# A change to a kernel

A Trainium2 kernel in raw Bass. Each change is traced through the code before it is run; then its result is given, and at the end why.

## The inputs

From the reference program:

~~~python
D_MODEL = 1024
BATCH = 1
SEQ = 1024
DEPTH = 1
DEC_BATCH = 8
DEC_SEQ = 4
PAST_LEN = 4096
PAGE_SIZE = 128
N_HEADS = 8
HEAD_DIM = 64
N_KV_HEADS = 2
N_IDX_HEADS = 4
IDX_DIM = 64
CONV_DIM = 512
CONV_WIDTH = 3
D_FF = 2816
N_META = 16
TOPK_MAX = 256
TOPK_FRACTION = 4
Q_BLOCK = 128
ROPE_THETA = 500000.0
ROPE_FRACTION = 4
NORM_EPS = 1e-6
kernel_name = "dsa_shortconv_gated_hybrid_step"
_drawn_inputs = setup_inputs
def setup_inputs(seed: int = 0) -> dict:
    key = jax.random.key(seed)
    ks = jax.random.split(key, 24)
    n_pages = PAST_LEN // PAGE_SIZE
    n_used = DEC_BATCH * n_pages
    n_pool = n_used + n_used // 4
    f32 = jnp.float32
    nrm = lambda k, shp, s: jax.random.normal(k, shp, f32) * s
    page_table = jax.random.permutation(ks[0], n_pool)[:n_used].reshape(DEC_BATCH, n_pages).astype(jnp.int32)
    return {
        "x_prompt": nrm(ks[1], (BATCH, SEQ, D_MODEL), 1.0),
        "x_sample": nrm(ks[2], (DEC_BATCH, DEC_SEQ, D_MODEL), 1.0),
        "cache_k": nrm(ks[3], (DEPTH, n_pool, PAGE_SIZE, N_KV_HEADS, HEAD_DIM), 1.0),
        "cache_v": nrm(ks[4], (DEPTH, n_pool, PAGE_SIZE, N_KV_HEADS, HEAD_DIM), 1.0),
        "cache_kidx": nrm(ks[5], (DEPTH, n_pool, PAGE_SIZE, IDX_DIM), 1.0),
        "state_conv": nrm(ks[6], (DEPTH, DEC_BATCH, CONV_WIDTH - 1, CONV_DIM), 1.0),
        "state_ffn_conv": nrm(ks[7], (DEPTH, DEC_BATCH, CONV_WIDTH - 1, D_FF), 1.0),
        "page_table": page_table,
        "meta_tokens": nrm(ks[8], (N_META, D_MODEL), 1.0),
        "w_in": nrm(ks[9], (DEPTH, D_MODEL, _proj_width()), D_MODEL ** -0.5),
        "w_pa": nrm(ks[10], (DEPTH, N_HEADS * HEAD_DIM, D_MODEL), (N_HEADS * HEAD_DIM) ** -0.5),
        "w_pb": nrm(ks[11], (DEPTH, CONV_DIM, D_MODEL), CONV_DIM ** -0.5),
        "w_o": nrm(ks[12], (DEPTH, D_MODEL, D_MODEL), D_MODEL ** -0.5),
        "conv_w": nrm(ks[13], (DEPTH, CONV_WIDTH, CONV_DIM), CONV_WIDTH ** -0.5),
        "norm1": 1.0 + nrm(ks[14], (DEPTH, D_MODEL), 0.01),
        "norm2": 1.0 + nrm(ks[15], (DEPTH, D_MODEL), 0.01),
        "ffn_up": nrm(ks[16], (DEPTH, D_MODEL, 2 * D_FF), D_MODEL ** -0.5),
        "ffn_conv_w": nrm(ks[17], (DEPTH, CONV_WIDTH, D_FF), CONV_WIDTH ** -0.5),
        "ffn_down": nrm(ks[18], (DEPTH, D_FF, D_MODEL), D_FF ** -0.5),
        "norm_final": 1.0 + nrm(ks[19], (D_MODEL,), 0.01),
    }
def setup_inputs(seed=0):
    import zlib
    import numpy as np
    out = dict(_drawn_inputs(seed))
    spreads = {}
    factors = {'norm1': 4.08,
     'norm2': 32.346,
     'norm_final': 32.218,
     'cache_k': 4.153,
     'cache_v': 4.668,
     'cache_kidx': 4.337}
    for name, (base, spread) in spreads.items():
        noise = np.random.default_rng([zlib.crc32(name.encode()), seed]).standard_normal(out[name].shape)
        drawn = base * np.exp(spread * noise) if base else spread * noise
        out[name] = __import__('jax').numpy.asarray(drawn.astype(out[name].dtype))
    for name, factor in factors.items():
        out[name] = (out[name] * factor).astype(out[name].dtype)
    return out
~~~

## The kernel

This version passes the check below. Parts that the changes do not touch are left out, as marked.

~~~python
import numpy as np
import concourse.bass as bass
from concourse import mybir
from collections import namedtuple
from contextlib import ExitStack
F32 = mybir.dt.float32
F32R = mybir.dt.float32r
BF16 = mybir.dt.bfloat16
U8 = mybir.dt.uint8
I32 = mybir.dt.int32
U32 = mybir.dt.uint32
ACT = mybir.ActivationFunctionType
# ... lines 13 to 15 left out
SEQ = 1024
META = 16
TP = SEQ + META
NB, DS = 8, 4
NS = NB * DS
PAST, PAGE = 4096, 128
# ... lines 22 to 25 left out
TW = 3 * CH
KB = D // 128
H, HD, NKV, G = 8, 64, 2, 4
NIH = 4
# ... lines 30 to 36 left out
NEG = -3.0e38
BIG = 1.0e30
QC, KC, VC, QIC, KIC, WIC = 0, 512, 640, 768, 1024, 1088
CBC, CCC, CXC, GAC, GBC = 1092, 1604, 2116, 2628, 3652
PW = 4676
NT = 9
ROWS = [128] * 8 + [TOK - 1024]
QROWS = [128] * 8 + [TP - 1024]
NK = [min(128 * (i + 1), TP) for i in range(NT)]
# ... lines 46 to 52 left out
MOFF = []
# ... lines 54 to 58 left out
SQ = PAST // 4
# ... lines 60 to 65 left out
NGA = PAST // GATHER
PPG = GATHER // PAGE
GRP = 512
NGRP = PAST // GRP
# ... lines 70 to 77 left out
class Map:
    R0 = BASE
    R1 = R0 + KB * TW * 4
    W = R1 + 2 * KB * TW * 4
    C = W + 9 * 4096
# ... lines 83 to 87 left out
        self.nc, self.at, self.end = nc, at, end
# ... lines 89 to 112 left out
def after(eng, sem, n):
    if isinstance(n, int):
        if n > 0:
            eng.wait_ge(sem, n)
    else:
        eng.wait_ge(sem, n)
def chunks(n, size=512):
    return [(a, min(size, n - a)) for a in range(0, n, size)]
# ... lines 121 to 134 left out
        self.rows = c("gather_rows", [128, NB * NGA], U32)
# ... lines 136 to 159 left out
    def flat(self, bank, n, rows=128):
        return self.ps[:].rearrange("p b c -> p (b c)")[0:rows, 512 * bank:512 * bank + n]
def tri(ap):
    return ap.rearrange("p (c n) -> p c n", c=3)
def split_product(pe, core, out_set, kblocks, wh, wl, bh, bl, rows=128, before=None):
    last = None
# ... lines 166 to 176 left out
    half = HD // 8
# ... lines 178 to 226 left out
    rows = [r2(f"x_rows{s}", [128, D]) for s in range(3)]
# ... lines 228 to 241 left out
        ins = core.i
# ... lines 243 to 351 left out
        last = pe.matmul(core.flat(7, 16, ROWS[t])[:, t:t + 1], total[:, 128 * t:128 * t + ROWS[t]],
                         core.c["ones"][:, 0:1], start=True, stop=True)
# ... lines 354 to 359 left out
def norm_stage(nc, core, which, name, ahead, total=None):
# ... lines 361 to 365 left out
    diagonal, scaled, hi, lo_even, lo_odd = sem("diagonal"), sem("scaled"), sem("hi"), sem("lo_even"), sem("lo_odd")
# ... lines 367 to 419 left out
    def __init__(self, core, sem, free, start=0):
        self.core, self.free, self.start = core, free, start
# ... lines 422 to 426 left out
        for (a, b, m), src in pieces:
            dst = self.core.wr[slot][:, a:b].rearrange("p (k m) -> p k m", m=m)
            sp.dma_start(dst, src).then_inc(self.arrived[slot], 16)
    def hi(self, act, n, slot, arrived, used, width=1024):
        act.wait_ge(self.arrived[slot], arrived)
        after(act, used, self.free(n))
        act.activation(self.core.wh[slot][:, 0:width], self.core.wr[slot][:, 0:width], ACT.Copy)\
            .then_inc(self.hi_done, 1)
    def lo(self, eng, n, slot, width=1024):
# ... lines 436 to 439 left out
        core = self.core
# ... lines 441 to 451 left out
        for n, (_, pieces) in enumerate(self.loads):
# ... lines 453 to 455 left out
    def hi(self, act, n):
        if n < len(self.loads):
            self.w.hi(act, n, n, 16 * len(self.loads[n][1]), None, self.loads[n][0])
# ... lines 459 to 506 left out
        self.mask = c("mask", [128, MW], BF16)
        self.smask = c("sample_mask", [128, SSW], BF16)
        self.qs = c("q_samples", [128, NB, 32])
        self.vh = c("v_hi", [128, NT, 128], F32R)
        self.vl = c("v_lo", [128, NT, 128], F32R)
# ... lines 512 to 515 left out
        self.row = [d(f"row{u}", [128, TW + 2]) for u in range(6)]
# ... lines 517 to 531 left out
        self.raw = [self.raw_qkv[:, u, 0:TW] for u in range(2 + G)]
# ... lines 533 to 540 left out
        self.kqh, self.kql = ([t[:, u, 0:TW] for u in range(1 + G)] for t in (self.kq_hi, self.kq_lo))
# ... lines 542 to 547 left out
        qb = QB0 + i
# ... lines 549 to 553 left out
        at = [Map.W + 3 * 4096 + size * x for x in range(12)]
# ... lines 555 to 557 left out
        self.core = core
        self.src = core.i["cache_kidx"].rearrange("a n (s q) d -> (a n s) (q d)", q=RUN)
# ... lines 560 to 566 left out
        at = (4 * sg + b4) * NGA + q
# ... lines 568 to 574 left out
    raw = [nc.alloc_sbuf_tensor_at(f"raw{u}", [128, TW], F32, offset=Map.R0 + 3 * 4320 + u * 4320) for u in range(3)]
# ... lines 576 to 579 left out
    kqh = [r(f"index_hi{u}", [128, TW], F32R) for u in range(2)]
    kql = [r(f"index_lo{u}", [128, TW], F32R) for u in range(2)]
# ... lines 582 to 589 left out
        scored, relued, summed, masked = sem("scored"), sem("relued"), sem("summed"), sem("masked")
        swapped, hi, lo, doubled = sem("swapped"), sem("hi"), sem("lo"), sem("doubled")
# ... lines 592 to 763 left out
def sample_index_stage(nc, core, hd, ahead):
# ... lines 765 to 772 left out
    with ExitStack() as ctx:
# ... lines 774 to 787 left out
        with nc.Block() as block:
            @block.sync
            def _(sp):
                n, at = QROWS[NT - 1], SOFF[NT - 1]
                for c in range(PACK):
                    for twice in range(2):
                        row = NS * c + n * twice
# ... lines 795 to 798 left out
            def _(pool):
# ... lines 800 to 809 left out
            def _(pe):
# ... lines 811 to 841 left out
            def _(act):
# ... lines 843 to 854 left out
            def _(dve):
                dve.memset(hd.ss[0:96, SQ:SSW], NEG)
                for rnd in range(rounds + 1):
# ... lines 858 to 861 left out
                    if rnd and rnd % 2 == 0:
                        q = rnd // 2 - 1
                        dve.wait_ge(summed, q + 1)
                        dst = hd.ss[32 * q:32 * q + 32, 0:SQ].rearrange("t (p j a) -> t a j p", j=pairs, a=2)
                        sums = core.flat(6, 1024)[32 * q:32 * q + 32, :].rearrange("t (a j p) -> t a j p", a=2, j=pairs)
# ... lines 867 to 872 left out
class Search:
    LINKS = 5 + NSEL - 2
    def __init__(self, core, hd, dve, own, counted, folded):
        self.core, self.hd, self.dve = core, hd, dve
        self.own, self.counted, self.folded = own, counted, folded
        self.at = 0
    def link(self, ins):
        ins.then_inc(self.own, 1)
        self.at = self.at + 1
    def sync(self):
        self.dve.wait_ge(self.own, self.at)
    def count(self, value, nth):
        hd = self.hd
        for x, i in enumerate([NSEL - 1, NSEL - 2, *range(NSEL - 2)]):
# ... lines 887 to 891 left out
            ins = self.dve.tensor_scalar(hd.junk[x % 2][:, 0:part.shape[1]], part, value(i), None,
# ... lines 893 to 898 left out
        hd, last = self.hd, NSEL - 2
# ... lines 900 to 905 left out
        hd, dve = self.hd, self.dve
# ... lines 907 to 929 left out
        hd = self.hd
# ... lines 931 to 934 left out
        hd = self.hd
# ... lines 936 to 946 left out
def gate_stage(nc, core, hd, w):
# ... lines 948 to 961 left out
    with ExitStack() as ctx:
        sem = Sems(nc, ctx, "gt")
        ready, free_a, free_d = sem("acc_ready"), sem("acc_free_a"), sem("acc_free_d")
        own, counted, folded = sem("own"), sem("counted"), sem("folded")
# ... lines 966 to 976 left out
        stored, zeroed, hi, v_hi = sem("stored"), sem("zeroed"), sem("hi"), sem("v_hi")
# ... lines 978 to 982 left out
        first = [CCC, CXC, CBC]
# ... lines 984 to 989 left out
        def masks(dve, find, turn):
# ... lines 991 to 1004 left out
            def places(i):
# ... lines 1006 to 1009 left out
                width = hd.part(i).shape[1]
# ... lines 1011 to 1014 left out
            for i in MASKS:
                part, kth = hd.part(i), kthf[:, i:i + 1]
                e, s = places(i)
                width = part.shape[1]
# ... lines 1019 to 1037 left out
        with nc.Block() as block:
            @block.sync
            def _(sp):
# ... lines 1041 to 1052 left out
                for m in range(2 + G):
# ... lines 1054 to 1058 left out
                    dst = core.wr[n % 3][:].rearrange("p (k v d) -> p k v d", k=KB, v=NKV)
# ... lines 1060 to 1090 left out
            def _(pe):
# ... lines 1092 to 1127 left out
                def rotate(u):
                    src, dst = of_rope(u)
# ... lines 1130 to 1181 left out
            def _(act):
# ... lines 1183 to 1193 left out
                with act.Fori(0, pairs) as i:
                    for part in range(6):
# ... lines 1196 to 1205 left out
                        row = act.snap(2 * i + jj)
# ... lines 1207 to 1214 left out
                def scale(x):
# ... lines 1216 to 1227 left out
                for m in range(third):
# ... lines 1229 to 1234 left out
                    act.mul(tri(hd.raw[m]), core.acc(n % 2), 1.0 if m < 2 else SM).then_inc(free_a, 1)
# ... lines 1236 to 1253 left out
                for u in range(1 + G):
                    act.wait_ge(*((roped, u + 1) if u < G else (roped_last, 1)))
                    act.activation(hd.kqh[u][:], of_rope(u)[0], ACT.Copy, scale=1.0 if u else -1.0).then_inc(hi, 1)
                    if u == 2:
                        scale(7)
                        act.wait_ge(short_stored, 16 * PACK * (G // 2))
                        for rows, tiles in v_parts:
                            ins = act.activation(hd.vh[rows, tiles, :], hd.v[rows, tiles, :], ACT.Copy)
                        ins.then_inc(v_hi, 1)
            @block.gpsimd
            def _(pool):
# ... lines 1265 to 1287 left out
                pool.memset(hd.mask[:, 0:MOFF[QB0]], 0.0).then_inc(causal, 1)
# ... lines 1289 to 1294 left out
                for x in range(1 + G):
# ... lines 1296 to 1298 left out
                    if x < G:
                        pool.wait_ge(sined, x + 1)
                        pool.wait_ge(cosined, x + 1)
                        pool.tensor_tensor(head, head, hd.sined[:], ALU.add).then_inc(roped, 1)
# ... lines 1303 to 1311 left out
            def _(dve):
                find = Search(core, hd, dve, own, counted, folded)
                find.start()
                steps = 1
# ... lines 1316 to 1369 left out
                def low(u):
                    dve.wait_ge(hi, u + 1)
# ... lines 1372 to 1385 left out
                dve.tensor_tensor(head, head, hd.sined[:], ALU.add).then_inc(roped_last, 1)
# ... lines 1387 to 1390 left out
                for v in range(NKV):
                    half = slice(64 * v, 64 * v + 64)
                    for g in range(G):
                        at = 16 * v + 4 * g
                        dve.tensor_copy(hd.qs[half, :, at:at + 4],
                                        hd.raw_qkv[half, 2 + g, TP:TOK].rearrange("p (b t) -> p b t", t=DS))
def attention_stage(nc, core, hd, ahead, block):
# ... lines 1398 to 1407 stand in the diff
    inv = behind("inverse_sums_wide", [128, G, NKV, 64])
    last_q = [behind(f"last_queries{x}", [128, G, 16], F32R) for x in range(2)]
    r0 = At(nc, Map.R0, Map.R0 + G * TW * 4)
    r2 = At(nc, Map.R2, Map.R2 + 4 * TW * 4 + 4 * TP)
# ... lines 1412 to 1419 left out
    got.append(r1("gathered_kv7", [128, RUN * 128]))
    freed = At(nc, (Map.C + 4 * CONSTS["cos"][0] + 31) // 32 * 32, Map.C + 4 * CONST_W)
    pt_at = freed.at
    kt = freed("keys_turned", [128, 4, GRP])
    pt = [nc.alloc_sbuf_tensor_at(f"sample_probs_turned{x}", [128, 4, 128], F32, offset=pt_at + 2048 * x) for x in range(2)]
    def turned_buffers(name, at, size, tiles, n):
# ... lines 1426 to 1435 stand in the diff
    EXP, PARTS_E = 25, 4
# ... lines 1437 to 1443 stand in the diff
    inverted, spread, normed, packed, own = (
        sem("inverted"), sem("spread"), sem("normed"), sem("packed"), sem("own"))
    padded, split_hi, split_lo = sem("padded"), sem("split_hi"), sem("split_lo")
    gathered = [sem(f"gathered{x}") for x in range(8)]
    keys_turned, kt_a, kt_d, s_logits, s_kept = (
        sem("keys_turned"), sem("kt_a"), sem("kt_d"), sem("sample_logits"), sem("sample_kept"))
    topped, s_exped, s_summed, s_inverted = (
        sem("sample_topped"), sem("sample_exped"), sem("sample_summed"), sem("sample_inverted"))
# ... lines 1452 to 1477 stand in the diff
        src = core.flat(4, len(heads) * len(tiles) * n, rows)\
# ... lines 1479 to 1490 stand in the diff
    for t in range(STEPS):
        upto = [int(2 * ITEMS * sum(weight[:x]) / sum(weight) + 1e-6) for x in (t, t + 1)]
        order = place_order[len(pieces(max(t - 1, 0)))]
        per_place = [sum(1 for x in range(upto[1] - upto[0]) if order[x % PARTS] == part) for part in range(PARTS)]
        for part in range(PARTS):
            due.append(due[-1] + per_place[part])
# ... lines 1497 to 1504 stand in the diff
    def diagonal(sg, v):
        p = slice(64 * v, 64 * v + 64)
        src = core.flat(6, 128)[p, :].rearrange("p (b v g t) -> p v g b t", b=4, v=NKV, g=G)[:, v]
        a = TP + 16 * sg
        return raw[p, :, a:a + 16].rearrange("p g (b t) -> p g b t", t=DS), src
    @block.sync
    def _(sp):
        sp.wait_ge(valued, FREED)
        ahead.fetch(sp)
    @block.tensor
    def _(pe):
# ... lines 1516 to 1522 stand in the diff
                    last = pe.transpose(core.flat(4, 512, rows)[:, a:a + n],
                                        probs[2 * (s % 2) + v][0:n, 128 * k:128 * k + rows], ident[0:n, 0:n])
# ... lines 1525 to 1542 stand in the diff
            n = rows_of(s)
            p_hi, p_lo, _ = buffers_of(s)
# ... lines 1545 to 1568 stand in the diff
            last.then_inc(spread, 1)
        def sample_item(y):
            sg, x = divmod(y, ITEMS)
            if x == 0:
                after(pe, s_result, sg)
# ... lines 1574 to 1580 left out
            elif x < 25:
                r, what = divmod(x - 1, 3)
                done = 2 * (NGRP * sg + r)
                if what < 2:
                    m = 8 * sg + r // 2
                    if what == 0:
                        pe.wait_ge(s_kept, (NGRP + 1) * sg + r + 1)
# ... lines 1588 to 1608 left out
            elif VT0 <= x < ITEMS - 1:
# ... lines 1610 to 1622 left out
                else:
                    out = core.flat(7, 128)
                    pe.wait_ge(p_copied, done + 1)
                    if grp < NGRP:
# ... lines 1627 to 1629 left out
                        for s in range(4):
                            for b4 in range(4):
                                last = pe.matmul(out[32 * b4:32 * b4 + 32, :], pt[grp % 2][:, s, 32 * b4:32 * b4 + 32],
                                                 got[4 * (m % 2) + b4][:, half(grp, s)],
# ... lines 1634 to 1636 left out
                    last.then_inc(s_valued, 1)
            elif x == ITEMS - 1:
                pe.wait_ge(o_copied, sg + 1)
                pe.transpose(core.flat(6, 128), o_sb[:], ident).then_inc(o_turned, 1)
        for t in range(STEPS + 2):
# ... lines 1642 to 1649 stand in the diff
                score(t)
            if t == STEPS + 1:
                spread_inverses(NT - 1, 2)
# ... lines 1653 to 1664 left out
    def _(act):
        def high(s, x):
            act.wait_ge(t_copied, count[s] + x + 1)
# ... lines 1668 to 1685 stand in the diff
            if 0 < x < 25:
                r, what = divmod(x - 1, 3)
                if what < 2:
                    act.wait_ge(keys_turned, 2 * (NGRP * sg + r) + what + 1)
                    act.wait_ge(s_logits, (NGRP + 1) * sg + r + 1)
                    act.activation(kt[:, 2 * what, :], core.flat(6, 512), ACT.Copy).then_inc(kt_a, 1)
            elif EXP <= x < EXP + PARTS_E:
# ... lines 1693 to 1697 left out
            elif VT0 <= x < ITEMS - 1:
                grp, what = divmod(x - VT0, 2)
                done = (NGRP + 1) * sg + grp
                if what == 0:
                    act.wait_ge(p_turned, done + 1)
                    if grp >= 2:
                        act.wait_ge(s_valued, done - 1)
# ... lines 1705 to 1709 left out
                elif grp == NGRP:
                    act.wait_ge(s_valued, done + 1)
                    act.wait_ge(s_inverted, sg + 1)
                    after(act, o_turned, sg)
                    act.activation(o_sb[:], core.flat(7, 128), ACT.Copy, scale=sinv[:, sg:sg + 1]).then_inc(o_copied, 1)
            elif x == ITEMS - 1:
                act.wait_ge(o_turned, sg + 1)
                for v in range(NKV):
                    dst, src = diagonal(sg, v)
                    ins = act.activation(dst, src, ACT.Copy)
                ins.then_inc(s_result, 1)
        act.activation(last_q[0][:], hd.kq_hi[:, 1:1 + G, 128 * LASTQ:TP], ACT.Copy).then_inc(packed, 1)
        for t in range(STEPS + 2):
            s = t - 1
            if 0 <= s < STEPS:
                high(s, 0)
# ... lines 1726 to 1737 stand in the diff
                evict(t - 2)
            for x in range(1, PARTS - 1):
                if 0 <= s < STEPS and x < len(pieces(s)):
                    high(s, x)
                if x == 1 and t >= 2 and late(t - 2):
                    evict(t - 2)
                for y in items(t, x + 1):
                    sample_item(y)
# ... lines 1746 to 1762 stand in the diff
    def _(pool):
        def gather(m, b4):
            sg, y = divmod(m, 8)
# ... lines 1766 to 1771 left out
        def gathers(y):
# ... lines 1773 to 1775 left out
            if 0 < x < 25 and what == 1 and r % 2:
                m = 8 * sg + r // 2 + 2
                pool.wait_ge(keys_turned, 2 * (NGRP * sg + r) + 2)
                for b4 in range(4):
                    gather(m, b4)
            if VT0 <= x and half_of == 1 and grp < NGRP and grp % 2 and 8 * sg + grp // 2 + 6 < 16:
                m = 8 * sg + 4 + grp // 2 + 2
                pool.wait_ge(s_valued, (NGRP + 1) * sg + grp + 1)
# ... lines 1784 to 1787 left out
                gather(m, b4)
        pool.memset(raw[:, :, TOK:TW], 0.0).then_inc(padded, 1)
        for t in range(STEPS + 2):
# ... lines 1791 to 1799 stand in the diff
            pool.wait_ge(gathered[slot], 16 * 8)
    @block.vector
    def _(dve):
        def copy(s, x):
            dve.wait_ge(turned, count[s] + x + 1)
            after(dve, valued, max(s - 1, 0))
            src, _, _, p_raw = piece(s, x)
            dve.tensor_copy(p_raw, src).then_inc(t_copied, 1)
        def low(s, x):
            dve.wait_ge(hi, count[s] + x + 1)
            _, p_hi, p_lo, p_raw = piece(s, x)
            dve.tensor_tensor(p_lo, p_raw, p_hi.bitcast(F32), ALU.subtract).then_inc(lo, 1)
# ... lines 1812 to 1820 stand in the diff
            dve.tensor_copy(inv[0:n, 0:heads, :, :], one_over[0:n, mine].rearrange("p (g v) -> p g v", v=NKV)
                            .unsqueeze(3).broadcast_to([n, heads, NKV, 64])).then_inc(inverted, 1)
        def norm(b, bank):
            n = rows_of(end_of(b)) if b else QROWS[LASTQ]
            dve.wait_ge(spread, b + 1)
            dve.wait_ge(evicted, end_of(b) + 1)
            mine = raw[:, :, columns(b)]
            dve.tensor_tensor(mine, mine, core.flat(bank, G * n).rearrange("p (g q) -> p g q", g=G), ALU.mult)\
                .then_inc(normed, 1)
        def sample_item(y):
            sg, x = divmod(y, ITEMS)
            if x == 0:
                dve.wait_ge(s_logits, (NGRP + 1) * sg + 1)
                dve.tensor_scalar(sp_[:, PAST:PAST + NS], core.flat(6, NS), 1.0, NEG, ALU.mult, ALU.max,
                                  accum_out=tops[:, NGRP:NGRP + 1]).then_inc(s_kept, 1)
            elif x < 25:
                r, what = divmod(x - 1, 3)
                if what < 2:
                    dve.wait_ge(keys_turned, 2 * (NGRP * sg + r) + what + 1)
                    dve.wait_ge(s_logits, (NGRP + 1) * sg + r + 1)
                    dve.tensor_copy(kt[:, 2 * what + 1, :], core.flat(7, 512)).then_inc(kt_d, 1)
                else:
                    dve.wait_ge(s_logits, (NGRP + 1) * sg + r + 2)
                    dve.tensor_scalar(sp_[:, GRP * r:GRP * r + GRP], core.flat(6, 512), 1.0, NEG, ALU.mult, ALU.max,
                                      accum_out=tops[:, r:r + 1]).then_inc(s_kept, 1)
            elif x == EXP:
                dve.wait_ge(s_kept, (NGRP + 1) * (sg + 1))
                dve.tensor_reduce(stop_[:, sg:sg + 1], tops[:], AX.X, ALU.max, negate=True).then_inc(topped, 1)
            elif x == VT0:
                dve.wait_ge(s_exped, PARTS_E * (sg + 1))
                dve.tensor_reduce(ssum[:, sg:sg + 1], ssum4[:, PARTS_E * sg:PARTS_E * (sg + 1)], AX.X, ALU.add)\
# ... lines 1852 to 1854 left out
        last_cols = slice(128 * LASTQ, TP)
        dve.tensor_copy(last_q[1][:], hd.kq_lo[:, 1:1 + G, last_cols]).then_inc(packed, 1)
        for t in range(STEPS + 2):
# ... lines 1858 to 1879 stand in the diff
                if 0 <= s < STEPS and x < len(pieces(s)):
                    copy(s, x)
                if 0 <= s < STEPS and x - 1 < len(pieces(s)):
# ... lines 1883 to 1885 left out
            if 0 <= s < STEPS and len(pieces(s)) == PARTS - 1:
                low(s, PARTS - 2)
            if block_ended(t, 1) >= 0:
                invert(block_ended(t, 1))
            if SPLIT < t <= SPLIT + G:
                g = t - SPLIT - 1
                dve.wait_ge(split_hi, g + 1)
                dve.tensor_tensor(core.rl[:, g, EARLY], raw[:, g, EARLY], core.rh[:, g, EARLY].bitcast(F32),
                                  ALU.subtract).then_inc(split_lo, 1)
            if t == STEPS + 1:
                dve.wait_ge(split_hi, G + 1)
# ... lines 1897 to 1907 stand in the diff
    sa = [r2(f"sig_a_in{s}", [128, TW]) for s in range(2)]
    mb = [r2(f"mix_b_in{s}", [128, TW]) for s in range(2)]
    part = [r2(f"gated{s}", [128, TW]) for s in range(2)]
    mixed = [r2(f"mixed{s}", [128, TW]) for s in range(2)]
    EARLY = 5
# ... lines 1913 to 1916 left out
        at = g2 if k < EARLY else g1
# ... lines 1918 to 1934 left out
    rows = [last2(f"y_rows{x}", [128, D]) for x in range(5)]
# ... lines 1936 to 1971 left out
    def _(sp):
# ... lines 1973 to 1980 left out
        sp.wait_ge(attention.s_valued, attention.sample_values)
        fetch_d(1, 1)
        for n in range(3, loads):
            if n < PA:
                sp.wait_ge(wm.lo_done, n - 2)
                for (parts, cols, m), src in pa_pieces(core, n):
                    dst = core.wr[n % 3][parts, cols].rearrange("p (g m) -> p g m", m=m)
                    sp.dma_start(dst, src).then_inc(wm.arrived[n % 3], 16)
# ... lines 1989 to 1998 left out
        def later(p, first=False, last=False):
# ... lines 2000 to 2017 left out
        later(0, first=True)
        with sp.Fori(1, L) as p_:
            later(p_)
        later(L, last=True)
# ... lines 2022 to 2034 left out
        for x in range(5):
            sp.wait_ge(stored[x], 16 * sum(parts[x::5]))
        sp.wait_ge(states_stored, 32)
    @block.tensor
    def _(pe):
        pe.wait_ge(attention.split_lo, attention.splits)
        for t in range(2 * KB):
            if t < KB:
# ... lines 2043 to 2045 left out
                split_product(pe, core, t % 2, G,
                              lambda k: core.wh[n % 3][:, 256 * k + at:256 * k + at + 128],
                              lambda k: core.wl[n % 3][:, 256 * k + at:256 * k + at + 128],
                              lambda k: core.rh[:, k, :], lambda k: core.rl[:, k, :]).then_inc(ready, 1)
            else:
# ... lines 2051 to 2053 left out
                wm.product(pe, n, n % 3, t % 2,
                           before=(lambda k: pe.wait_ge(mix_lo, k + 1)) if t == KB else None).then_inc(ready, 1)
# ... lines 2056 to 2067 left out
        def project(slot, done, before=None):
            split_product(pe, core, slot, KB,
                          lambda k: core.wh[slot][:, 128 * k:128 * k + 128],
                          lambda k: core.wl[slot][:, 128 * k:128 * k + 128],
                          lambda k: gh[k][:], lambda k: gl[k][:], before=before).then_inc(done, 1)
# ... lines 2073 to 2154 left out
    def _(act):
# ... lines 2156 to 2272 left out
    def _(pool):
# ... lines 2274 to 2344 left out
    def _(dve):
# ... lines 2346 to 2402 left out
        def convolve(j):
            us = u[:, TP:TOK].rearrange("p (b t) -> p b t", t=DS)
            new = p[:, 2 + TP:2 + TOK].rearrange("p (b t) -> p b t", t=DS)
            first = isinstance(j, int) and j == 0
# ... lines 2407 to 2410 left out
            row = states[:, bass.ds(j, 1), :]
# ... lines 2412 to 2425 left out
        def add(p_, before=None):
# ... lines 2427 to 2459 left out
        add(L, before=lambda k: add_up(k, y_sq, y_total))
# ... lines 2461 to 2484 left out
def program(nc, ins, outs):
    core = Core(nc, ins, outs)
    core.hd = Heads(nc)
    hd = core.hd
    def first():
        ix = index_ahead(nc, core)
        gt = gate_ahead(nc, core)
        core.index_keys = IndexKeys(nc, core, hd)
# ... lines 2493 to 2503 left out
def kernel(x_prompt, x_sample, cache_k, cache_v, cache_kidx, state_conv, state_ffn_conv, page_table,
# ... lines 2505 to 2514 left out
    ins = {name: nc.dram_tensor(f"in_{name}", list(a.shape), I32 if name == "page_table" else F32,
# ... lines 2516 to 2521 left out
~~~

## The check

Each version is built for the chip and then run in the instruction-level simulator with its race detector on. The run must end, and the outputs must be finite and agree with the reference within bounds. A version can fail by a data race, a semaphore race, a deadlock, NaN or inf, wrong values, a read of memory that it has not written, or a refusal by the build. The simulator fills memory that was never written with NaN and refuses most reads of bytes that still belong to an earlier tile.

## Change 1, to the kernel above

~~~diff
--- before.py
+++ after.py
@@ -1398,10 +1398,15 @@
     core.rh = nc.alloc_sbuf_tensor_at("attention_hi", [128, G, TW], F32R, offset=Map.R0)
     core.rl = nc.alloc_sbuf_tensor_at("attention_lo", [128, G, TW], F32R, offset=Map.R0 + G * TW * 4)
     raw = nc.alloc_sbuf_tensor_at("attention", [128, G, TW], F32, offset=Map.R0 + G * TW * 4)
-    LASTQ, STEPS = NT - 1, 1 + G * (NT - 1)
+    LASTQ, SHORT = NT - 1, 2
+    steps = [(LASTQ, (0,))] + [(qb, (g,)) for qb in range(LASTQ - 1, SHORT - 1, -1) for g in range(G)]
+    steps += [(1, (0, 1)), (1, (2, 3)), (0, tuple(range(G)))]
+    STEPS, LONG = len(steps), 1 + G * (LASTQ - SHORT)
+    before = [sum(len(heads) for _, heads in steps[:x]) for x in range(STEPS + 1)]
+    PAIRS = before[STEPS]
     r1 = At(nc, Map.R1, Map.R1 + 22528)
     probs = [r1(f"probs{x}", [128, TP]) for x in range(4)]
-    top, sums, one_over = (r1(name, [128, 2 * STEPS]) for name in ("row_min", "sums", "inverse_sums"))
+    top, sums, one_over = (r1(name, [128, 2 * PAIRS]) for name in ("row_min", "sums", "inverse_sums"))
     tops, stop_, ssum4, ssum, sinv = (r1(n, [128, w]) for n, w in (
         ("sample_maxima", NGRP + 1), ("sample_top", 2), ("sample_part_sums", 8), ("sample_sums", 2), ("sample_inverse", 2)))
     behind = At(nc, Map.R1 + 22528 + 2 * (1 + G) * 4320, Map.W)
@@ -1426,10 +1431,9 @@
         shape = [128, tiles, NKV, n]
         return [tuple(nc.alloc_sbuf_tensor_at(f"{name}{what}{x}", shape, kind, offset=at + size * (2 * x + half))
                       for what, half, kind in (("_hi", 0, F32R), ("_lo", 1, F32R), ("", 1, F32))) for x in range(2)]
-    SHORT = 2
     last_buffers = turned_buffers("last_turned", Map.W, 9216, NT, G * 16)
     buffers = turned_buffers("probs_turned", Map.W, 9216, NT - 1, 128)
-    short_buffers = turned_buffers("short_turned", Map.C - 8192, 2048, SHORT, 128)
+    short_buffers = turned_buffers("short_turned", Map.C - 16384, 4096, G, 128)
     keys = core.i["cache_k"].rearrange("a n (s q) v d -> (a n s) (q v d)", q=RUN)
     values_ = core.i["cache_v"].rearrange("a n (s q) v d -> (a n s) (q v d)", q=RUN)
     ident, place = core.c["ident"], core.place[:]
@@ -1437,7 +1441,7 @@
     VT0 = EXP + PARTS_E + 1
     ITEMS = VT0 + 2 * (NGRP + 1) + 1
     PARTS = 5
-    FREED = 1 + G * (LASTQ - SHORT)
+    FREED = LONG
     sem = Sems(nc, None, "at")
     logits, masked, exped, turned, t_copied = sem("logits"), sem("masked"), sem("exped"), sem("turned"), sem("t_copied")
     hi, lo, valued, evicted = sem("hi"), sem("lo"), sem("valued"), sem("evicted")
@@ -1452,26 +1456,33 @@
     p_turned, p_copied, s_valued, o_copied, o_turned, s_result = (
         sem("p_turned"), sem("p_copied"), sem("s_valued"), sem("o_copied"), sem("o_turned"), sem("s_result"))
     def block_of(s):
-        return LASTQ if s == 0 else LASTQ - 1 - (s - 1) // G
+        return steps[s][0]
     def rows_of(s):
         return G * QROWS[LASTQ] if s == 0 else 128
     def end_of(b):
-        return G * b
+        return max(x for x, (qb, _) in enumerate(steps) if qb == LASTQ - b)
+    def width_of(s):
+        return NK[steps[s][0]] * len(steps[s][1])
+    def stats(s):
+        qb, heads = steps[s]
+        return [(m, slice(NK[qb] * m, NK[qb] * m + NK[qb]), 2 * (before[s] + m)) for m in range(len(heads))]
+    def values_bank(m):
+        return (5, 3)[m // 2]
     def first_bank(s, v):
         return (5 if s == 0 else 2) * v
     def pieces(s):
         qb = block_of(s)
         if qb == LASTQ:
             return [((0,), range(8), 128), ((1,), range(8), 128), ((0, 1), range(8, 9), QROWS[LASTQ])]
-        if qb < 2:
-            return [((0, 1), range(qb + 1), 128)]
+        if qb < SHORT:
+            return [((v,), range(G), 128) for v in range(NKV)]
         runs = [range(0, qb + 1)] if qb < 4 else [range(0, 4), range(4, qb + 1)]
         return [((v,), run, 128) for v in range(NKV) for run in runs]
     count = [0]
     for s in range(STEPS):
         count.append(count[-1] + len(pieces(s)))
     def buffers_of(s):
-        return (last_buffers if s == 0 else buffers if block_of(s) >= SHORT else short_buffers)[s % 2]
+        return (last_buffers if s == 0 else buffers if s < LONG else short_buffers)[s % 2]
     def piece(s, x):
         heads, tiles, rows = pieces(s)[x]
         n, v = rows_of(s), slice(heads[0], heads[-1] + 1)
@@ -1479,12 +1490,13 @@
             .rearrange("p (k v n) -> p k v n", v=len(heads), n=n)
         return (src, *(t[0:rows, tiles[0]:tiles[-1] + 1, v, :] for t in buffers_of(s)))
     def block_ended(t, lag):
-        return (t - lag) // G if 0 <= t - lag < STEPS and (t - lag) % G == 0 else -1
+        ends = [end_of(b) for b in range(NT)]
+        return ends.index(t - lag) if t - lag in ends else -1
     def columns(b):
         qb = LASTQ - b
         return slice(128 * qb, 128 * qb + QROWS[qb])
-    weight = [3.6 - 0.15 * block_of(t) for t in range(STEPS)]
-    FIRST_ITEM, LAST_ITEM = 2, 31
+    weight = [3.6 - 0.15 * qb for qb, _ in steps]
+    FIRST_ITEM, LAST_ITEM = 2, STEPS - 1
     weight = [w if FIRST_ITEM <= t < LAST_ITEM else 0 for t, w in enumerate(weight)]
     place_order = {1: (0, 2, 1, 3, 4), 2: (2, 0, 1, 3, 4), 3: (3, 1, 4, 0, 2), 4: (3, 4, 1, 0, 2)}
     due = [0]
@@ -1497,8 +1509,9 @@
     def items(t, part):
         at = PARTS * t + part
         return range(due[at], due[at + 1]) if t < STEPS else range(0)
-    SPLIT = STEPS - 4
-    EARLY, NEXT, OWN = slice(128 * SHORT, TP), slice(128, 128 * SHORT), slice(TP, TW)
+    SPLIT = STEPS - G + 1
+    EARLY, NEXT, OWN = slice(128 * (SHORT + 1), TP), slice(128 * SHORT, 128 * (SHORT + 1)), slice(TP, TW)
+    SECOND = slice(128, 128 * SHORT)
     def half(r, s):
         a = 128 * (4 * (r % 2) + s)
         return slice(a, a + 128)
@@ -1516,7 +1529,7 @@
         def turn(s, x):
             heads, tiles, rows = pieces(s)[x]
             n, a = rows_of(s), 0
-            pe.wait_ge(exped, 2 * s + heads[-1] + 1)
+            pe.wait_ge(exped, 2 * before[s + 1] - NKV + heads[-1] + 1)
             after(pe, t_copied, count[s] + x)
             for k in tiles:
                 for v in heads:
@@ -1525,18 +1538,21 @@
                     a += n
             last.then_inc(turned, 1)
         def score(s):
-            qb = block_of(s)
+            qb, heads = steps[s]
             n, q = rows_of(s), slice(128 * qb, 128 * qb + QROWS[qb])
-            after(pe, masked, 2 * s)
+            after(pe, masked, 2 * before[s])
             if s == 0:
                 pe.wait_ge(packed, 2)
-            for a, width in chunks(NK[qb]):
-                for x, (half, ks) in enumerate(((0, hd.kqh), (0, hd.kql), (1, hd.kqh))):
-                    for v in range(NKV):
-                        p = slice(64 * v, 64 * v + 64)
-                        mine = last_q[half][p, :, :].rearrange("p g q -> p (g q)") if s == 0 else                                 (hd.kqh, hd.kql)[half][1 + (s - 1) % G][p, q]
-                        last = pe.matmul(core.flat(first_bank(s, v), NK[qb], n)[:, a:a + width], mine,
-                                         ks[0][p, a:a + width], start=(x == 0), stop=(x == 2))
+            for m, g in enumerate(heads):
+                for a, width in chunks(NK[qb]):
+                    at = NK[qb] * m + a
+                    for x, (half, ks) in enumerate(((0, hd.kqh), (0, hd.kql), (1, hd.kqh))):
+                        for v in range(NKV):
+                            p = slice(64 * v, 64 * v + 64)
+                            mine = last_q[half][p, :, :].rearrange("p g q -> p (g q)") if s == 0 else \
+                                (hd.kqh, hd.kql)[half][1 + g][p, q]
+                            last = pe.matmul(core.flat(first_bank(s, v), width_of(s), n)[:, at:at + width], mine,
+                                             ks[0][p, a:a + width], start=(x == 0), stop=(x == 2))
             last.then_inc(logits, 1)
         def values(s, part):
             qb = block_of(s)
@@ -1545,24 +1561,27 @@
             if part == 0:
                 pe.wait_ge(lo, count[s + 1])
                 after(pe, evicted, s)
-                if s and (s - 1) % G == 0:
+                if s <= LONG and s and (s - 1) % G == 0:
                     pe.wait_ge(normed, (s - 1) // G + 1)
-            cut = qb + 1 if qb < 2 else (qb + 1) // 2
-            for k in range(cut) if part == 0 else range(cut, qb + 1):
-                rows = min(128, NK[qb] - 128 * k)
-                for x, (a, b) in enumerate(((hd.vh, p_hi), (hd.vh, p_lo), (hd.vl, p_hi))):
-                    last = pe.matmul(core.flat(5, NKV * n).rearrange("p (v n) -> p v n", v=NKV),
-                                     a[0:rows, k, :], b[0:rows, k, :, :], start=(k == 0 and x == 0),
-                                     stop=(k == qb and x == 2))
-                if k == qb:
-                    last.then_inc(valued, 1)
+            cut = qb + 1 if qb < SHORT else (qb + 1) // 2
+            tiles = range(cut) if part == 0 else range(cut, qb + 1)
+            for m in range(len(steps[s][1])):
+                out = core.flat(values_bank(m) , 512)[:, NKV * n * (m % 2):NKV * n * (m % 2 + 1)]
+                for k in tiles:
+                    rows, tile = min(128, NK[qb] - 128 * k), (qb + 1) * m + k
+                    for x, (a, b) in enumerate(((hd.vh, p_hi), (hd.vh, p_lo), (hd.vl, p_hi))):
+                        last = pe.matmul(out.rearrange("p (v n) -> p v n", v=NKV),
+                                         a[0:rows, k, :], b[0:rows, tile, :, :], start=(k == 0 and x == 0),
+                                         stop=(k == qb and x == 2))
+            if qb in tiles:
+                last.then_inc(valued, 1)
         def spread_inverses(b, bank):
             n = rows_of(end_of(b))
             pe.wait_ge(inverted, b + 1)
             if bank == 5:
                 pe.wait_ge(evicted, end_of(b) + 1)
             else:
-                pe.wait_ge(masked, 2 * STEPS)
+                pe.wait_ge(masked, 2 * PAIRS)
             for g in range(G if b else 1):
                 last = pe.transpose(core.flat(bank, 512)[:, n * g:n * g + n],
                                     inv[0:n, g, :, :].rearrange("p v d -> p (v d)"), ident[0:n, 0:n])
@@ -1642,8 +1661,10 @@
             s = t - 1
             if 0 <= s < STEPS:
                 turn(s, 0)
-                if block_ended(t, 3) >= 0:
+                if 0 <= block_ended(t, 3) < NT - SHORT:
                     spread_inverses(block_ended(t, 3), 5)
+            if t == STEPS:
+                spread_inverses(NT - SHORT, 1)
             for y in items(t, 0):
                 sample_item(y)
             if t < STEPS:
@@ -1668,18 +1689,21 @@
             _, p_hi, _, p_raw = piece(s, x)
             act.activation(p_hi, p_raw, ACT.Copy).then_inc(hi, 1)
         def late(s):
-            return block_of(s) >= 2
+            return block_of(s) >= SHORT
         def evict(s):
             qb, n = block_of(s), rows_of(s)
             act.wait_ge(valued, s + 1)
+            heads = steps[s][1]
             for v in range(NKV):
                 p = slice(64 * v, 64 * v + 64)
-                src = core.flat(5, NKV * n)[p, n * v:n * v + n]
-                if s == 0:
-                    dst, src = raw[p, :, columns(0)], src.rearrange("p (g q) -> p g q", g=G)
-                else:
-                    dst = raw[p, (s - 1) % G, 128 * qb:128 * qb + n]
-                ins = act.activation(dst, src, ACT.Copy)
+                for m in range(0, len(heads), 2):
+                    some = heads[m:m + 2]
+                    src = core.flat(values_bank(m), NKV * n * len(some))[p, :].rearrange("p (m v n) -> p m v n", v=NKV, n=n)
+                    if s == 0:
+                        dst, src = raw[p, :, columns(0)], src[:, 0, v, :].rearrange("p (g q) -> p g q", g=G)
+                    else:
+                        dst, src = raw[p, some[0]:some[-1] + 1, 128 * qb:128 * qb + n], src[:, :, v, :]
+                    ins = act.activation(dst, src, ACT.Copy)
             ins.then_inc(evicted, 1)
         def sample_item(y):
             sg, x = divmod(y, ITEMS)
@@ -1726,12 +1750,13 @@
             for y in items(t, 0):
                 sample_item(y)
             if t < STEPS:
-                n, k = rows_of(t), NK[block_of(t)]
-                for v in range(NKV):
-                    row, x = probs[2 * (t % 2) + v][0:n, 0:k], 2 * t + v
-                    act.wait_ge(masked, x + 1)
-                    act.activation(row, row, ACT.Exp, scale=-1.0, bias=top[0:n, x:x + 1],
-                                   accum_out=sums[0:n, x:x + 1]).then_inc(exped, 1)
+                n = rows_of(t)
+                for _, cols, first in stats(t):
+                    for v in range(NKV):
+                        row, x = probs[2 * (t % 2) + v][0:n, cols], first + v
+                        act.wait_ge(masked, x + 1)
+                        act.activation(row, row, ACT.Exp, scale=-1.0, bias=top[0:n, x:x + 1],
+                                       accum_out=sums[0:n, x:x + 1]).then_inc(exped, 1)
             for y in items(t, 1):
                 sample_item(y)
             if t >= 2 and not late(t - 2):
@@ -1746,17 +1771,21 @@
             if SPLIT <= t < SPLIT + G:
                 g = t - SPLIT
                 if g == 0:
-                    act.wait_ge(normed, NT - SHORT)
-                else:
-                    ahead.hi(act, g - 1)
+                    act.wait_ge(normed, NT - SHORT - 1)
+                    act.wait_ge(s_valued, 2 * (NGRP + 1) - 3)
+                elif g > 1:
+                    ahead.hi(act, g - 2)
                 act.activation(core.rh[:, g, EARLY], raw[:, g, EARLY], ACT.Copy).then_inc(split_hi, 1)
             if t == STEPS:
-                act.wait_ge(normed, NT - 1)
+                ahead.hi(act, 2)
+                act.wait_ge(normed, NT - SHORT)
                 act.wait_ge(s_valued, 2 * (NGRP + 1))
                 act.wait_ge(s_result, 2)
                 act.wait_ge(padded, 1)
                 act.activation(core.rh[:, :, NEXT], raw[:, :, NEXT], ACT.Copy)
                 act.activation(core.rh[:, :, OWN], raw[:, :, OWN], ACT.Copy).then_inc(split_hi, 1)
+        act.wait_ge(normed, NT - 1)
+        act.activation(core.rh[:, :, SECOND], raw[:, :, SECOND], ACT.Copy).then_inc(split_hi, 1)
         act.wait_ge(normed, NT)
         act.activation(core.rh[:, :, 0:128], raw[:, :, 0:128], ACT.Copy).then_inc(split_hi, 1)
     @block.gpsimd
@@ -1791,9 +1820,9 @@
             for x in range(PARTS):
                 for y in items(t, x):
                     gathers(y)
+        pool.wait_ge(valued, STEPS - 1)
         ahead.lo(pool, 0)
-        pool.wait_ge(valued, STEPS)
-        pool.wait_ge(split_lo, G + 2)
+        pool.wait_ge(split_lo, G + 3)
         for n in range(1, 3):
             ahead.lo(pool, n)
         for slot in range(8):
@@ -1812,9 +1841,9 @@
         def invert(b):
             s = end_of(b)
             n = rows_of(s)
-            first, heads = (0, 1) if b == 0 else (2 * (s - G + 1), G)
+            first, heads = (0, 1) if b == 0 else (2 * (1 + G * (b - 1)), G)
             mine = slice(first, first + NKV * heads)
-            dve.wait_ge(exped, 2 * s + 2)
+            dve.wait_ge(exped, 2 * before[s + 1])
             dve.reciprocal(one_over[0:n, mine], sums[0:n, mine]).then_inc(own, 1)
             dve.wait_ge(own, b + 1)
             after(dve, spread, b)
@@ -1858,22 +1887,23 @@
             s = t - 1
             if 0 <= s < STEPS:
                 copy(s, 0)
-                if block_ended(t, 3) >= 0:
+                if 0 <= block_ended(t, 3) < NT - SHORT:
                     norm(block_ended(t, 3), 5)
             for y in items(t, 0):
                 sample_item(y)
             if t < STEPS:
                 qb = block_of(t)
-                n, k = rows_of(t), NK[qb]
+                n = rows_of(t)
                 dve.wait_ge(logits, t + 1)
                 if t >= 2:
                     dve.wait_ge(turned, count[t - 1])
-                for v in range(NKV):
-                    x = 2 * t + v
-                    dve.tensor_tensor_reduce(out=probs[2 * (t % 2) + v][0:n, 0:k],
-                                             in0=core.flat(first_bank(t, v), k, n),
-                                             in1=hd.mask[0:n, MOFF[qb]:MOFF[qb] + k], scale=1.0, scalar=-NEG,
-                                             op0=ALU.add, op1=ALU.min, accum_out=top[0:n, x:x + 1]).then_inc(masked, 1)
+                for _, cols, first in stats(t):
+                    for v in range(NKV):
+                        x = first + v
+                        dve.tensor_tensor_reduce(out=probs[2 * (t % 2) + v][0:n, cols],
+                                                 in0=core.flat(first_bank(t, v), width_of(t), n)[:, cols],
+                                                 in1=hd.mask[0:n, MOFF[qb]:MOFF[qb] + NK[qb]], scale=1.0, scalar=-NEG,
+                                                 op0=ALU.add, op1=ALU.min, accum_out=top[0:n, x:x + 1]).then_inc(masked, 1)
             for y in items(t, 1):
                 sample_item(y)
             for x in range(1, PARTS - 1):
@@ -1897,11 +1927,13 @@
                 for at in (NEXT, OWN):
                     ins = dve.tensor_tensor(core.rl[:, :, at], raw[:, :, at], core.rh[:, :, at].bitcast(F32), ALU.subtract)
                 ins.then_inc(split_lo, 1)
+        norm(NT - SHORT, 1)
         norm(NT - 1, 2)
-        dve.wait_ge(split_hi, G + 2)
-        dve.tensor_tensor(core.rl[:, :, 0:128], raw[:, :, 0:128], core.rh[:, :, 0:128].bitcast(F32), ALU.subtract)\
-            .then_inc(split_lo, 1)
-    return Handover(split_lo, G + 2, s_valued, 2 * (NGRP + 1), s_result, 2)
+        for x, at in enumerate((SECOND, slice(0, 128))):
+            dve.wait_ge(split_hi, G + 2 + x)
+            dve.tensor_tensor(core.rl[:, :, at], raw[:, :, at], core.rh[:, :, at].bitcast(F32), ALU.subtract)\
+                .then_inc(split_lo, 1)
+    return Handover(split_lo, G + 3, s_valued, 2 * (NGRP + 1), s_result, 2)
 Handover = namedtuple("Handover", "split_lo splits s_valued sample_values s_result sample_results")
 def mix_and_ffn_stage(nc, core, wm, block, attention):
     r2 = At(nc, Map.R2, Map.END)
~~~

### Trace

1. Hunks in order.
 - Setup: a `steps` list. STEPS goes from 33 to 28, LONG = 25, PAIRS = 33, and `top/sums/one_over` stay 66 wide.
 - `short_buffers` grow to 4 x 4096 bytes at Map.C-16384. FREED = LONG.
 - Helpers: `end_of`, `width_of`, `stats`, `values_bank` (banks 5 and 3), `pieces`, `block_ended`, `weight`, LAST_ITEM = 27.
 - SPLIT = 25; EARLY = 384:TP, NEXT = 256:384, SECOND = 128:256.
 - PE: `turn`, `score`, `values`, the masked wait, and `spread_inverses(7, 1)` at t = 28.
 - ACT: `evict`, Exp, the split, and the order of `ahead.hi`.
 - Pool: waits on `valued` 27 and `split_lo` 7.
 - DVE: `invert`, masks, `norm(7,1)`, two tail splits. Handover becomes G + 3.

2. Steps by hand. Step 0 is (8,(0,)). Steps 1..24 are qb 7..2 with one head each. Step 25 = (1,(0,1)), 26 = (1,(2,3)), 27 = (0,(0,1,2,3)). `before` = 25, 27, 29, 33 at indices 25..28. `end_of` gives 0, 4, ..., 24, 26, 27. Statistic columns: step 25 has 50..53, step 26 has 54..57, step 27 has 58..65, all inside 66.

3. Score. For step 25, `width_of` = 512, and head m writes columns 256m of banks 0 (v=0) and 2 (v=1). Does the second head's `start=(x == 0)` spoil the first? The Trainium skill's PSUM page says `first_mm` clears bits, not data. Head 0's three products per bank all issue before head 1's, so its group is closed. The wait `after(pe, masked, 2 * before[s])` is 50, 54, 58 for steps 25, 26, 27, which equals all earlier masks. Closed.

4. Masks and Exp. `stats(27)` gives columns 0, 128, 256, 384, each 128 wide, with first = 58, 60, 62, 64. The probs are TP wide, so 512 fits. DVE reads one PSUM input; the mask is in SBUF. ACT waits `masked >= x+1`, and increments follow the same (m, v) order. Reuse of probs waits `turned >= count[t-1]`, all pieces up to step t-2.

5. Turn. The exped wait for step 1 is 4-2+v+1 = 3+v, the old value. For step 25 it is 53+v: v=0 needs columns 50 and 52, hence 53 increments. For step 27, v=0 waits 65 and its last column is 64. A piece is 1 x 4 x 128 = 512 columns, exactly bank 4. `place_order` has a key 2, so the two pieces index it legally. ACT runs `high(s,1)` at x=1. DVE's `copy(s, x)` for x=1 has its printed guard; the line of the matching low is partly left out, but the guard `x - 1 < len(pieces(s))` covers x-1 = 0 and 1.

6. Values. For short steps cut = qb+1, so part 0 holds all tiles. Part 1 has an empty range and `if qb in tiles` is false, so `last` is not touched. Tile (qb+1)m+k matches probs column NK·m+128k. Outputs are 256 columns per head: a step's first two heads fill bank 5, and in step 27 heads 2 and 3 fill bank 3. Is bank 3 idle? Short logits use banks 0 and 2 only. Bank 3's last readers were masks of qb >= 4, covered by masked waits PE already made. `evict` splits the bank as (m v n), the same layout, and its destination is [64, heads, 128]. Each head's group closes before the next opens.

7. Bank 5 sharing. The spread for b=6 is at t = 27 and waits `evicted` 25. `values(25)` waits `normed` 7, since (25-1)%4 = 0 and s <= LONG. The call line for values is left out; that wait orders it against the norm provided it follows the spread, as `evict(t - 2)` suggests. Steps 26 and 27 come later on PE.

8. Inverses. `invert(7)` runs at t = 27: first = 50, 8 columns, exped 58, and it needs spread 7, issued by PE at the start of t = 27. PE at t = 28 spreads b=7 into bank 1, needing inverted 8 and masked 66, both reachable by the end of DVE's t = 27. `invert(8)` at t = 28 takes columns 58..65 after spread 8. PE's t = 29 spread needs inverted 9. `block_ended(29,3)` would be 7, but at t = 29 s is 28 = STEPS and the guard `0 <= s < STEPS` skips it, so there is no double norm. No cycle is formed.

9. Short buffers. The range is W+20480..W+36864. Long x=0 is W..W+18432, x=1 W+18432..W+36864. Step 25 uses short x=1, and its copy waits `valued` 24, so step 23 is finished. Step 26 uses x=0 after `valued` 25; step 27 uses x=1 after `valued` 26. Each is free by then.

10. Weights ahead. The allocation of `wr`, `wh`, `wl` is not printed; three 4096-byte slots each in that order fits Map. Then `wr` ends at W+12288 and the fetch waits `valued` 25. `wh[0]`, `wh[1]` end at W+20480, below the short buffers. `wh[2]` overlaps step 26's hi half: `ahead.hi(act, 2)` at t = 28 follows `evict(26)`, which waited `valued` 27. `wl[0]` overlaps step 26's lo half: Pool waits `valued >= 27`. `wl[1]` and `wl[2]` overlap step 27's and wait `split_lo` 7, which follows its eviction. hi order stays 0, 1, 2.

11. Could ACT's new wait `s_valued >= 15` at t = 25 hang? ITEMS = 49, 98 in all. The weights sum to 74.55, with 67.65 before t = 25 and 71.1 through it. int(98·67.65/74.55) = 88 and int(98·71.1/74.55) = 93, so t = 25 carries items 88..92, one per part. The 15th value is sg 1, group 5, second half: 49+30+11 = 90, part 2. ACT's item 89 is in part 1, ahead of the split. Pool's gather of m = 14 depends on s_valued 11. PE can reach item 90 with nothing ACT issues later. No hang.

12. Is 15 enough for `core.rh` over R0? The placement of `got` is left out. Under the old schedule (weights 88.65, items up to 93 by t = 29) item 93 is group 7 and makes ACT wait `s_valued >= done - 1` = 15 before g = 0. Item 96 gives 18 before g = 1. New: 15 explicitly at g = 0; at t = 26 items 93..97 are issued first, and item 96 waits 18 before g = 1. The guarantee is as strong in both places. Since m = 14, the last even-slot gather, is consumed at 15, the number also fits even slots in R0.

13. Split. `normed` 6 covers blocks 8..3, columns 384:1040 = EARLY. `normed` 7 covers NEXT, 8 SECOND, 9 the first 128. `split_hi` counts 4+1+1+1 = 7, and DVE waits 6 then 7 in the tail. `split_lo` = 4+1+2 = 7 = G+3 in both the Pool wait and Handover. DVE's g loop runs t = 26..29, inside range(30). `rl` aliases `raw`, and norms of columns 256:384, 128:256 and 0:128 precede their own in-place subtraction. `norm(7,1)` waits spread 8 and evicted 27. Its read of bank 1 is over before PE's next stage, gated by `split_lo` 7. The subtraction after it waits a `split_hi` that follows `normed`, so the same-engine read is ordered.

14. Weighing. No fault was met. The riskiest new access is ACT's early write of `core.rh[:, 0, EARLY]` over gathered values, closed by `act.wait_ge(s_valued, 2 * (NGRP + 1) - 3)`; next is `wl[0]` over short buffer 0, closed by `pool.wait_ge(valued, STEPS - 1)`. What stays open is the unprinted memory layout and PE's inner order. The forecast is a pass.

Verdict before the run: it passes the check (chance of passing: 85 in 100).

### Result

The version passed the check. It also gave the right result on a Trainium2 chip.

## Why change 1 passed

A near version failed with a data race:

~~~text
RaceCondition: Single-core race (core 0)
WRITE(attention_hi_4960) without proper synchronization with prior op WRITE(gathered_kv0_4979) that updates at_gathered0 to 128, but this WRITE only waited on at_gathered0 >= 112 since its last clear or decrement (16 increments before that are not counted). The prior op is SDMA packets on SWDGE queue 0 (qPoolDynamic) engines 0,1,2,3,4,5,6,7,8,9,10,11,12,13,14,15 (#88 on engine 0).
[cut]
~~~

From that version to this one:

~~~diff
--- before.py
+++ after.py
@@ -1510,5 +1510,5 @@
         at = PARTS * t + part
         return range(due[at], due[at + 1]) if t < STEPS else range(0)
-    SPLIT = STEPS - G - 1
+    SPLIT = STEPS - G + 1
     EARLY, NEXT, OWN = slice(128 * (SHORT + 1), TP), slice(128 * SHORT, 128 * (SHORT + 1)), slice(TP, TW)
     SECOND = slice(128, 128 * SHORT)
@@ -1773,4 +1773,5 @@
                 if g == 0:
                     act.wait_ge(normed, NT - SHORT - 1)
+                    act.wait_ge(s_valued, 2 * (NGRP + 1) - 3)
                 elif g > 1:
                     ahead.hi(act, g - 2)
~~~

The riskiest point is the first early split. ACT writes `core.rh[:, g, EARLY]` in `attention_hi` at `Map.R0`, and the near version's message shows that `attention_hi` shares bytes with `gathered_kv0`. Each even m adds 16 to `at_gathered0`. The eighth even m is m = 14, which brings the count to 128. PE reads that set in value groups 4 and 5 of the second sample half, and group 5 brings `s_valued` to 9 + 6 = 15. `act.wait_ge(s_valued, 2 * (NGRP + 1) - 3)` demands exactly 15, so both the gather and PE's reads are finished before the write. PE's own wait on the gather is in left-out lines.

The near version had `SPLIT = STEPS - G - 1` = 23 and no such wait. Through t = 23 only items up to 83 are issued, and item 83 is group 2. ACT was therefore ordered only behind `at_gathered0` >= 112 (m = 12), while the gather that reaches 128 was unordered, as the message says. At SPLIT = 25 alone, item 91's wait on `s_valued` would be only for 14, one short of group 5's reads. Item 91 also waits `p_turned` >= 16, whose producing lines on PE are left out; if PE posts it after item 90's matmuls, it may already order those reads, so the printed code does not show whether the new wait is needed at SPLIT = 25. That middle form was not run.

The deciding rule comes from the message: a write over DMA-filled bytes must be ordered after that DMA's completion, for example by a wait on its full count, direct or through its consumer.

The trace in hindsight. The forecast was right. Steps 11 and 12 decided it: they derive the value 15, show that PE can reach item 90 without anything ACT issues later, and compare with the old item 93. Step 12 left the placement of `got` open; the near version's message settles the overlap of `attention_hi` with `gathered_kv0`. Step 7 rested on the left-out call of `values`, step 10 on a guessed order of `wr`, `wh` and `wl`. The pass shows no race in either place but does not confirm the guessed layout.

To carry over. When a write into shared bytes moves earlier in a software pipeline, recount which gather into those bytes is last and which consumer count proves it was read. Check that the writing engine waits for that count itself or for something ordered after it, since work items that used to precede the write may have supplied the order.
